# A change to a kernel

A Trainium2 kernel in raw Bass. Each change is traced through the code before it is run; then its result is given, and at the end why.

## The inputs

From the reference program:

~~~python
D_MODEL = 1024
BATCH = 1
SEQ = 2048
DEPTH = 1
DEC_BATCH = 8
DEC_SEQ = 16
PAST_LEN = 128
CHUNK = 64
D_MIX = D_MODEL
D_A = D_MIX // 2
D_B = D_MIX - D_A
N_GROUPS_A = 4
GROUP_DIM_A = D_A // N_GROUPS_A
GMLP_CHUNK = 128
N_HEADS_B = 8
HEAD_DIM_B = D_B // N_HEADS_B
LEFT_CHUNKS = 8
BAND = (LEFT_CHUNKS + 1) * CHUNK
MAX_REL = 128
N_REL = 2 * MAX_REL + 1
D_IN = 3 * D_A + 4 * D_B
ALPHA = (2 * DEPTH) ** 0.25
BETA = (8 * DEPTH) ** -0.25
LN_EPS = 1e-5
kernel_name = "hybrid_gmlp_bandattn_stream_step"
_drawn_inputs = setup_inputs
def setup_inputs(seed: int = 0) -> dict:
    key = jax.random.key(seed)
    ks = jax.random.split(key, 13)
    kv_past = min(LEFT_CHUNKS * CHUNK, PAST_LEN)
    def nrm(k, shape):
        return jax.random.normal(k, shape, jnp.float32)
    return {
        'x_prompt': nrm(ks[0], (BATCH, SEQ, D_MODEL)),
        'x_sample': nrm(ks[1], (DEC_BATCH, DEC_SEQ, D_MODEL)),
        'cache_k': nrm(ks[2], (DEPTH, DEC_BATCH, kv_past, N_HEADS_B, HEAD_DIM_B)),
        'cache_v': nrm(ks[3], (DEPTH, DEC_BATCH, kv_past, N_HEADS_B, HEAD_DIM_B)),
        'w_in': nrm(ks[4], (DEPTH, D_MODEL, D_IN)) * (D_MODEL ** -0.5),
        'w_sgu': nrm(ks[5], (DEPTH, N_GROUPS_A, GMLP_CHUNK, GMLP_CHUNK)) * (GMLP_CHUNK ** -0.5),
        'b_sgu': 1.0 + 0.1 * nrm(ks[6], (DEPTH, N_GROUPS_A, GMLP_CHUNK)),
        'ln_v_g': 1.0 + 0.1 * nrm(ks[7], (DEPTH, D_A)),
        'ln_v_b': 0.02 * nrm(ks[8], (DEPTH, D_A)),
        'rel_bias': 0.2 * nrm(ks[9], (DEPTH, N_HEADS_B, N_REL)),
        'w_out': nrm(ks[10], (DEPTH, D_MIX, D_MODEL)) * (D_MIX ** -0.5 * BETA),
        'ln_g': 1.0 + 0.1 * nrm(ks[11], (DEPTH, D_MODEL)),
        'ln_b': 0.02 * nrm(ks[12], (DEPTH, D_MODEL)),
    }
def setup_inputs(seed=0):
    import zlib
    import numpy as np
    out = dict(_drawn_inputs(seed))
    spreads = {}
    factors = {'b_sgu': 4.051, 'ln_v_b': 2.957, 'rel_bias': 8.0, 'ln_b': 2.906}
    for name, (base, spread) in spreads.items():
        noise = np.random.default_rng([zlib.crc32(name.encode()), seed]).standard_normal(out[name].shape)
        drawn = base * np.exp(spread * noise) if base else spread * noise
        out[name] = __import__('jax').numpy.asarray(drawn.astype(out[name].dtype))
    for name, factor in factors.items():
        out[name] = (out[name] * factor).astype(out[name].dtype)
    return out
~~~

## The kernel

This version passes the check below. Parts that the changes do not touch are left out, as marked.

~~~python
import numpy as np
import concourse.bass as bass
from concourse import mybir
from contextlib import ExitStack
P = 128
D = 1024
KC = D // P
SEQ = 2048
SB, SN = 8, 16
T = SEQ + SB * SN
TILES = T // P
PTILES = SEQ // P
GRP = 4
HD = 64
HEADS = 8
PAST = 128
SKEYS = PAST + SN
WIN = 640
CLIP = 128
REL = 6 * P
KEEP = 512
NGROUPS = 28
CHUNKS = [(0, 512), (512, 512), (1024, 384), (1408, 384), (1792, 384)]
NCH = len(CHUNKS)
ALPHA = 2.0 ** 0.25
EPS = 1e-5
QSCALE = -(HD ** -0.5)
MASKED = 3.0e38
GELU_GROUPS = [("u", 0), ("za", 0), ("va", 0), ("u", 1), ("za", 1), ("va", 1)]
PAIR_GROUPS = ["q", "k", "v", "z"]
LOOP_A = 2
LOOP_B = 4
def hybrid_stream_step(nc, x, w_all, w_sgu, b_sgu, ln_v_g, ln_v_b, rel_rev, ln_g, ln_b,
                       cache_k, cache_v, y_out, v_all, k_tail, gv_out):
    f32, f32r = mybir.dt.float32, mybir.dt.float32r
    ALU = mybir.AluOpType
    ACT = mybir.ActivationFunctionType
    ctx = ExitStack()
    with ctx:
        def dram(name, shape, dt=f32):
            return nc.dram_tensor(name, shape, dt).ap()
# ... lines 42 to 50 left out
        def sb(stack, name, shape, dt=f32):
            return stack.enter_context(nc.sbuf_tensor(name, shape, dt))
# ... lines 53 to 61 left out
def input_projection(nc, x, w_all, w_sgu, b_sgu, ln_v_g, ln_v_b, rel_rev, s_gate, s_va, s_q, s_k, s_z, s_y,
                     s_rel, s_skew, v_all, k_tail, gv_out, ident, qs, ks):
    f32, f32r = mybir.dt.float32, mybir.dt.float32r
    ALU = mybir.AluOpType
    ACT = mybir.ActivationFunctionType
    ctx = ExitStack()
    with ctx:
        def sb(name, shape, dt=f32):
            return ctx.enter_context(nc.sbuf_tensor(name, shape, dt))
        def sem(name):
            return ctx.enter_context(nc.semaphore(name))
# ... lines 73 to 99 left out
        bank = [ctx.enter_context(nc.psum_tensor(f"bank{c}", [P, 512], f32)) for c in range(NCH)]
        tg_ps = ctx.enter_context(nc.psum_tensor("tg_ps", [P, 512], f32))
        tv_ps = ctx.enter_context(nc.psum_tensor("tv_ps", [P, 512], f32))
        mix_ps = ctx.enter_context(nc.psum_tensor("mix_ps", [P, 512], f32))
# ... lines 104 to 147 left out
        N_A = LOOP_A * len(GELU_GROUPS)
        A_J, B_J = len(GELU_GROUPS), len(PAIR_GROUPS)
        XHALVES = 2 * TILES
# ... lines 151 to 157 left out
            def load_x(tile, s):
                sp.dma_start(x_in[s], x[bass.ts(tile, P), :]).then_inc(x_loaded[s], 16)
# ... lines 160 to 197 left out
            def load_gmlp(tile):
                sp.dma_start(va_t, s_va[:, :, bass.ts(tile, P)].rearrange("g c t -> c g t")).then_inc(va_loaded, 16)
                sp.dma_start(gate_t, s_gate[:, :, bass.ts(tile, P)].rearrange("g c t -> c g t")).then_inc(gate_loaded, 16)
# ... lines 201 to 204 left out
            def store_kn(c, p):
                t0, nt = ((1536, 2), (1792, 3))[c]
                sp.wait_ge(tv_copied, p * 7 + c + 2)
                sp.dma_start(k_tail[t0 - 1536:t0 - 1536 + nt * P, bass.ts(p, P)].rearrange("(n t) c -> t n c", t=P),
                             kn[:, 0:nt, :]).then_inc(kn_stored, 16)
            def store_vn(c, p):
                t0, n = CHUNKS[c]
                sp.wait_ge(tv_copied, p * 7 + c + 4)
                sp.dma_start(v_all[t0:t0 + n, bass.ts(p, P)].rearrange("(n t) c -> t n c", t=P),
                             st_b[c % 2][:, 0:n].rearrange("t (n c) -> t n c", c=P)).then_inc(st_b_stored[c % 2], 16)
# ... lines 215 to 252 left out
        def _(pool):
            nc.gpsimd.memset(minus_half[:], -0.5).then_inc(const_ready, 1)
            nc.gpsimd.memset(eps[:], EPS).then_inc(const_ready, 1)
            nc.gpsimd.memset(ident[:], 1.0).then_inc(const_ready, 1)
            nc.gpsimd.memset(st_b[0][:], 0.0).then_inc(zeroed, 1)
            nc.gpsimd.memset(vt[:], 0.0).then_inc(rel_filled, 1)
            pool.wait_ge(const_ready, 3)
            nc.gpsimd.affine_select(out=ident[:], in_=ident[:], compare_op=ALU.is_equal, fill=0.0, base=0,
                                    pattern=[[-1, P]], channel_multiplier=1).then_inc(const_ready, 1)
            for full, held, need in ((st_a[0], par_loaded, 64), (st_b[0], blocks_loaded, 16 * SB)):
                pool.wait_ge(held, need)
                v = full[:].rearrange("p (g s) -> p g s", g=GRP)
                nc.gpsimd.affine_select(out=v, in_=v, compare_op=ALU.is_ge, fill=0.0, base=0,
                                        pattern=[[0, GRP], [-1, P]], channel_multiplier=1).then_inc(const_ready, 1)
            def gmlp(n):
                pool.wait_ge(mv_ready, n + 1)
                nc.gpsimd.tensor_tensor(rstd[:], mv[:, 1:2], eps[:], ALU.add).then_inc(var_eps, 1)
                pool.wait_ge(var_eps, n + 1)
                nc.gpsimd.tensor_tensor(rstd[:], rstd[:], minus_half[:], ALU.pow).then_inc(rstd_ready, 1)
                pool.wait_ge(tg_read, n + 2)
                nc.gpsimd.tensor_tensor(vn, vn, lnvg[:], ALU.mult).then_inc(vn_step, 1)
                pool.wait_ge(vn_step, n + 1)
                nc.gpsimd.tensor_tensor(vn, vn, lnvb[:], ALU.add).then_inc(vn_ready, 1)
                pool.wait_ge(mix_read, n + 2)
                pool.wait_ge(gate_loaded, n * 16 + 16)
                nc.gpsimd.tensor_tensor(ya, ya, gate_t, ALU.mult).then_inc(ya_full, 1)
            with pool.Fori(0, TILES) as n:
                gmlp(n)
        @block.scalar
        def _(act):
            def load_w(n, s):
                act.dma_start(raw[s][:], w_all[n, :, :, :]).then_inc(raw_loaded[s], 16)
            def high_part(s, loads):
                act.wait_ge(raw_loaded[s], loads * 16)
                nc.scalar.activation(wh[s][:], raw[s][:], ACT.Copy).then_inc(wh_done, 1)
# ... lines 288 to 290 left out
            def x_high(n, b, tile):
                act.wait_ge(x_turned, n + 1)
                nc.scalar.activation(xh[:, 4 * (b % 2):4 * (b % 2) + 4, bass.ts(tile, P)],
                                     bank[b][:].rearrange("p (k t) -> p k t", k=4), ACT.Copy).then_inc(xh_done, 1)
# ... lines 295 to 299 left out
            def split(n, s, loads):
                act.wait_ge(w_ready, n)
                load_w(n + 1, 1 - s)
                high_part(s, loads)
            act.wait_ge(wt_turned, 2)
            with act.Fori(0, LOOP_A) as i:
                na = nb = 0
                for j, (kind, h) in enumerate(GELU_GROUPS):
                    for c, (t0, n) in enumerate(CHUNKS):
# ... lines 309 to 312 left out
                        elif kind == "za":
                            act.wait_ge(st_b_stored[nb % 2], i * 80 + 16 * (nb // 2) + 16)
                            nc.scalar.activation(st_b[nb % 2][:, 0:n], src, ACT.Tanh, scale=0.5).then_inc(act_read, 1)
                            nb += 1
                        else:
                            act.wait_ge(st_a_stored[na % 2], i * 80 + 16 * (na // 2) + 16)
                            nc.scalar.activation(st_a[na % 2][:, 0:n], src, ACT.Gelu).then_inc(evac[c], 1)
                            na += 1
                        if c == 1:
                            split(i * A_J + j + 1, (j + 1) % 2, i * (A_J // 2) + (j + 1) // 2 + 1)
            with act.Fori(0, LOOP_B) as p:
                for j, kind in enumerate(PAIR_GROUPS):
                    for c, (t0, n) in enumerate(CHUNKS):
# ... lines 326 to 328 left out
                        if kind in "qk":
# ... lines 330 to 333 left out
                            if kind == "k" and c == 3:
                                nc.scalar.activation(kf[:, 0:256], src[:, 128:384], ACT.Copy).then_inc(kf_full, 1)
                            if kind == "k" and c == 4:
                                nc.scalar.activation(ks[:, p, :], src[:, 256:384], ACT.Copy)
                                nc.scalar.activation(kf[:, 256:640], src, ACT.Copy).then_inc(kf_full, 1)
                            nc.scalar.activation(st_a[e % 2][:, 0:n].bitcast(f32r), src, ACT.Copy,
                                                 scale=scale).then_inc(act_read, 1)
                        elif kind == "v":
                            if c > 0:
                                act.wait_ge(tv_done, p * 7 + 2 + c)
                            nc.scalar.activation(vt[:, 0:n], src, ACT.Copy).then_inc(evac[c], 1)
                        else:
                            act.wait_ge(st_b_stored[e % 2], 160 + p * 160 + 16 * (e // 2) + 16)
                            nc.scalar.activation(st_b[e % 2][:, 0:n], src, ACT.Tanh, scale=0.5).then_inc(act_read, 1)
                        if c == 1:
                            split(N_A + p * B_J + j + 1, (j + 1) % 2, N_A // 2 + p * (B_J // 2) + (j + 1) // 2 + 1)
            act.wait_ge(raw_loaded[1], 16 * (NGROUPS // 2 + 1))
        @block.vector
        def _(dve):
# ... lines 353 to 356 left out
            def low_part(n, s):
                dve.wait_ge(wh_done, n + 1)
                nc.vector.tensor_tensor(wl[s][:], raw[s][:], wh[s][:].bitcast(f32), ALU.subtract).then_inc(w_ready, 1)
            low_part(0, 0)
            def x_low(n, b, tile):
                dve.wait_ge(xh_done, n + 1)
                at = (slice(None), slice(4 * (b % 2), 4 * (b % 2) + 4), bass.ts(tile, P))
                nc.vector.tensor_tensor(xl[at], bank[b][:].rearrange("p (k t) -> p k t", k=4),
                                        xh[at].bitcast(f32), ALU.subtract).then_inc(xbank_free, 1)
            with dve.Fori(0, PTILES // 2) as i:
                for b in range(4):
# ... lines 368 to 384 left out
            def silu_twice(n, c, st, handed):
                dve.wait_ge(act_read, handed)
                nc.vector.scalar_tensor_tensor(out=st, in0=st, scalar=1.0, in1=bank[c][:, 0:n], op0=ALU.add,
                                               op1=ALU.mult).then_inc(evac[c], 1)
# ... lines 389 to 401 left out
            def gmlp_stats(n):
                dve.wait_ge(tg_done, n + 1)
                nc.vector.bn_stats(stats[:], tg_ps[:]).then_inc(stats_ready, 1)
                dve.wait_ge(stats_ready, n + 1)
                dve.nop(nofuse=True)
                nc.vector.bn_aggr(mv[:], stats[:]).then_inc(mv_ready, 1)
            def gmlp_normalise(n):
                dve.wait_ge(rstd_ready, n + 1)
                nc.vector.tensor_scalar(vn, tg_ps[:], mv[:, 0:1], rstd[:], ALU.subtract, ALU.mult).then_inc(tg_read, 1)
            def gmlp_mixed(n, offset):
                dve.wait_ge(mix_done, n + 1)
                dve.wait_ge(ya_stored, n * 16 + 16)
                nc.vector.tensor_tensor(ya, mix_ps[:].rearrange("p (g t) -> p g t", g=GRP), offset[:],
                                        ALU.add).then_inc(mix_read, 1)
            def copy_kn(c, p):
                nt = (2, 3)[c]
                dve.wait_ge(tv_done, p * 7 + c + 1)
                dve.wait_ge(kn_stored, p * 32 + 16 * c + 16)
                nc.vector.tensor_copy(kn[:, 0:nt, :].rearrange("t n c -> t (n c)"),
                                      tv_ps[:, 0:nt * P]).then_inc(tv_copied, 1)
            def copy_vn(c, p):
                n = CHUNKS[c][1]
                dve.wait_ge(tv_done, p * 7 + 3 + c)
                dve.wait_ge(st_b_stored[c % 2], 160 + p * 160 + 16 * ((10 + c) // 2) + 16)
                nc.vector.tensor_copy(st_b[c % 2][:, 0:n], tv_ps[:, 0:n]).then_inc(tv_copied, 1)
# ... lines 427 to 460 left out
        def _(pe):
            pe.wait_ge(const_ready, 4)
            def turn_x(n, b, s):
                pe.wait_ge(xbank_free, n + 1)
                for k in range(4):
                    kc = 4 * (b % 2) + k
                    last = nc.tensor.transpose(bank[b][:, k * P:(k + 1) * P], x_in[s][:, kc * P:(kc + 1) * P], ident[:])
                last.then_inc(x_turned, 1)
            with pe.Fori(0, PTILES // 2) as i:
                for s in range(2):
# ... lines 471 to 476 left out
            for n, (src, dst) in enumerate(((st_a[0], tg_ps), (st_b[0], tv_ps))):
                pe.wait_ge(const_ready, 5 + n)
                for g in range(GRP):
                    last = nc.tensor.transpose(dst[:, g * P:(g + 1) * P], src[:, g * P:(g + 1) * P], ident[:])
                last.then_inc(wt_turned, 1)
            pe.wait_ge(wt_ready, 2)
            pe.wait_ge(xbank_free, XHALVES + 4)
            def project(n, c, s):
                t0, width = CHUNKS[c]
                if c == 0:
                    pe.wait_ge(w_ready, n + 1)
                pe.wait_ge(evac[c], n + 1)
                for kc in range(KC):
                    for a, (w, xx) in enumerate(((wh, xh), (wh, xl), (wl, xh))):
                        last = nc.tensor.matmul(bank[c][:, 0:width], w[s][:, kc, :], xx[:, kc, t0:t0 + width],
                                                start=kc == 0 and a == 0, stop=kc == KC - 1 and a == 2)
                last.then_inc(proj_done, 1)
            with pe.Fori(0, LOOP_A) as i:
                for j in range(A_J):
                    for c in range(NCH):
                        project(i * A_J + j, c, j % 2)
            def turn_va(n):
                pe.wait_ge(va_loaded, n * 16 + 16)
                pe.wait_ge(tg_read, n + 1)
                for g in range(GRP):
                    last = nc.tensor.transpose(tg_ps[:, g * P:(g + 1) * P], va_t[:, g, :], ident[:])
                last.then_inc(tg_done, 1)
            def mix(n, w):
                pe.wait_ge(vn_ready, n + 1)
                pe.wait_ge(mix_read, n + 1)
                for g in range(GRP):
                    last = nc.tensor.matmul(mix_ps[:, g * P:(g + 1) * P], vn[:, g * P:(g + 1) * P], w[:, g, :],
                                            start=True, stop=True)
                last.then_inc(mix_done, 1)
            def turn_k(c, p):
                pe.wait_ge(kf_full, p * 2 + c + 1)
                pe.wait_ge(tv_copied, p * 7 + c + 1)
                for n, t in enumerate(((0, 1), (2, 3, 4))[c]):
                    last = nc.tensor.transpose(tv_ps[:, n * P:(n + 1) * P], kf[:, t * P:(t + 1) * P], ident[:])
                last.then_inc(tv_done, 1)
            def turn_v(c, p):
                pe.wait_ge(evac[c], N_A + p * B_J + 2 + 2)
                pe.wait_ge(tv_copied, p * 7 + 3 + c)
                for n in range(CHUNKS[c][1] // P):
                    last = nc.tensor.transpose(tv_ps[:, n * P:(n + 1) * P], vt[:, n * P:(n + 1) * P], ident[:])
                last.then_inc(tv_done, 1)
            with pe.Fori(0, LOOP_B) as p:
                for j, kind in enumerate(PAIR_GROUPS):
# ... lines 525 to 541 left out
def skewed(s_skew, heads, queries, past, keys):
    first = WIN - 1 - past
    flat = s_skew.rearrange("h i m -> h (i m)")[heads, first:first + queries * REL]
    return flat.rearrange("h (i m) -> i h m", m=REL)[:, :, 0:keys]
def key_tiles(t):
    return min(t, 4) + 1
def turned_banks(t):
    return -(-2 * key_tiles(t) // 4)
def attention(nc, w_all, s_q, s_k, s_z, s_y, s_skew, v_all, ident, wo_h, wo_l):
    f32, f32r = mybir.dt.float32, mybir.dt.float32r
    ALU = mybir.AluOpType
    ACT = mybir.ActivationFunctionType
    ctx = ExitStack()
    with ctx:
        def sb(name, shape, dt=f32):
            return ctx.enter_context(nc.sbuf_tensor(name, shape, dt))
        def sem(name):
            return ctx.enter_context(nc.semaphore(name))
# ... lines 560 to 564 left out
        bias = sb("bias", [P, 2, WIN])
        prob = [sb(f"prob{s}", [P, WIN]) for s in range(4)]
        low = sb("low", [P, 4])
        den = sb("den", [P, 4])
        rden = sb("rden", [P, 4])
        pt = [sb(f"pt{s}", [P, 10, P]) for s in range(2)]
        yst = [sb(f"yst{s}", [P, 512]) for s in range(2)]
        raw_o = [sb(f"raw_o{s}", [P, KC, P]) for s in range(2)]
        s_ps = [ctx.enter_context(nc.psum_tensor(f"s_ps{h}", [P, 2, 512], f32)) for h in range(2)]
        pt_ps = [ctx.enter_context(nc.psum_tensor(f"pt_ps{h}", [P, 4, P], f32)) for h in range(2)]
        o_ps = [ctx.enter_context(nc.psum_tensor(f"o_ps{h}", [P, 512], f32)) for h in range(2)]
        chunk_loaded = [sem(f"chunk_loaded{c}") for c in range(4)]
        bias_loaded = sem("bias_loaded")
        masked = sem("masked")
        bias_ready = sem("bias_ready")
        scored = sem("scored")
        biased = sem("biased")
# ... lines 582 to 585 left out
        pt_copied = sem("pt_copied")
        pv_done = sem("pv_done")
        y_ready = sem("y_ready")
        y_stored = [sem(f"y_stored{s}") for s in range(2)]
        raw_o_loaded = [sem(f"raw_o_loaded{s}") for s in range(2)]
        wo_high = sem("wo_high")
        wo_done = sem("wo_done")
        CHUNK_DMAS = 8
        BANKS = [0]
        for t in range(PTILES):
            BANKS.append(BANKS[-1] + turned_banks(t))
        assert BANKS[-1] % 2 == 0
        PER = BANKS[-1]
        block = ctx.enter_context(nc.Block())
        @block.sync
        def _(sp):
            for s in range(2):
                sp.sem_inc(y_stored[s], 16)
            def load_bias(pair):
                sp.dma_start(bias_next[:], skewed(s_skew, bass.ts(pair, 2), P, WIN - P, WIN)).then_inc(bias_loaded, 16)
            def load_chunk(pair, c):
                at = slice(512 * c, 512 * c + 512)
                for part in range(2):
                    qsrc = s_q[part, pair, :, at].rearrange("(h d) t -> d h t", h=2)
                    for half in range(2):
                        sp.dma_start(q[64 * half:64 * half + 64, :, part, at].bitcast(f32), qsrc).then_inc(chunk_loaded[c], 16)
                    ksrc = s_k[part, pair, :, at].rearrange("(h d) t -> d h t", h=2)
                    sp.dma_start(k[64 * part:64 * part + 64, :, at].bitcast(f32), ksrc).then_inc(chunk_loaded[c], 16)
                sp.dma_start(v[:, 4 * c:4 * c + 4, :],
                             v_all[at, bass.ts(pair, P)].rearrange("(n t) c -> t n c", t=P)).then_inc(chunk_loaded[c], 16)
                sp.dma_start(z[:, at], s_z[pair, :, at]).then_inc(chunk_loaded[c], 16)
            def store_y(pair, c):
                sp.wait_ge(y_ready, pair * PTILES + 4 * c + 4 + 2)
                sp.dma_start(s_y[pair + GRP, :, 512 * c:512 * c + 512], yst[c % 2][:]).then_inc(y_stored[c % 2], 16)
            load_bias(0)
            for c in range(4):
                load_chunk(0, c)
            with sp.Fori(0, GRP - 1) as pair:
                sp.wait_ge(bias_ready, pair * 2 + 2)
                load_bias(pair + 1)
                store_y(pair, 0)
                store_y(pair, 1)
                load_chunk(pair + 1, 0)
                store_y(pair, 2)
                load_chunk(pair + 1, 1)
                store_y(pair, 3)
                load_chunk(pair + 1, 2)
                load_chunk(pair + 1, 3)
            for c in range(4):
                store_y(GRP - 1, c)
            for s in range(2):
                sp.wait_ge(y_stored[s], 16 + 16 * 2 * GRP)
        @block.scalar
        def _(act):
            def exponent(pair, t, h):
                n, s = key_tiles(t) * P, (2 * t + h) % 4
                act.wait_ge(biased, pair * 32 + 2 * t + h + 1 + 2)
                nc.scalar.activation(prob[s][:, 0:n], prob[s][:, 0:n], ACT.Exp, bias=low[:, s:s + 1],
                                     scale=-1.0, accum_out=den[:, s:s + 1]).then_inc(expd, 1)
            def copy_turned(pair, t, e):
                m = min(4, 2 * key_tiles(t) - 4 * e)
                act.wait_ge(pv_done, pair * PTILES + t + 1)
                act.wait_ge(turned, pair * PER + BANKS[t] + e + 1)
                nc.scalar.activation(pt[t % 2][:, 4 * e:4 * e + m, :],
                                     pt_ps[(BANKS[t] + e) % 2][:, 0:m, :], ACT.Copy).then_inc(pt_copied, 1)
            with act.Fori(0, GRP) as pair:
                act.wait_ge(wo_done, pair * 2 + 2)
                for s in range(2):
                    act.dma_start(raw_o[s][:], w_all[pair * 2 + (NGROUPS + s), :, :, :]).then_inc(raw_o_loaded[s], 16)
                for step in range(PTILES + 1):
                    if step < PTILES:
                        exponent(pair, step, 0)
                    for e in range(turned_banks(step - 1) if step >= 1 else 0):
                        copy_turned(pair, step - 1, e)
                        if e == 0 and step < PTILES:
                            exponent(pair, step, 1)
                    if step == 0:
                        exponent(pair, step, 1)
                for s in range(2):
                    act.wait_ge(raw_o_loaded[s], pair * 16 + 16)
                    nc.scalar.activation(wo_h[:, :, bass.ts(pair * 2 + s, P)], raw_o[s][:], ACT.Copy).then_inc(wo_high, 1)
        @block.vector
        def _(dve):
            dve.sem_inc(biased, 2)
            dve.sem_inc(pt_copied, 2)
            dve.sem_inc(y_ready, 2)
            dve.sem_inc(wo_done, 2)
            def add_bias(pair, t, h):
                n, s = key_tiles(t) * P, (2 * t + h) % 4
                dve.wait_ge(scored, pair * 32 + 2 * t + h + 1)
                dve.nop(nofuse=True)
                if n > 512:
                    src = s_ps[h][:, :, 0:WIN // 2]
                    out, b = (a.rearrange("p (a b) -> p a b", a=2) for a in (prob[s][:], bias[:, h, :]))
                else:
                    src, out, b = s_ps[h][:, 0, 0:n], prob[s][:, 0:n], bias[:, h, WIN - n:WIN]
                nc.vector.tensor_tensor_reduce(out=out, in0=src, in1=b, scale=1.0, scalar=MASKED,
                                               op0=ALU.add, op1=ALU.min, accum_out=low[:, s:s + 1]).then_inc(biased, 1)
            def normalise(pair, t, h):
                n, s = key_tiles(t) * P, (2 * t + h) % 4
                dve.wait_ge(expd, pair * 32 + 2 * t + h + 1)
                nc.vector.reciprocal(rden[:, s:s + 1], den[:, s:s + 1]).then_inc(rden_ready, 1)
                dve.wait_ge(rden_ready, pair * 32 + 2 * t + h + 1)
                nc.vector.tensor_scalar(prob[s][:, 0:n], prob[s][:, 0:n], rden[:, s:s + 1], None,
                                        ALU.mult).then_inc(normed, 1)
            def gate(pair, t):
                c = t // 4
                if t % 4 == 0:
                    dve.wait_ge(y_stored[c % 2], pair * 32 + 16 * (c // 2) + 16)
                dve.wait_ge(pv_done, pair * PTILES + t + 1 + 2)
                nc.vector.scalar_tensor_tensor(
                    out=yst[c % 2][:, (t % 4) * P:(t % 4 + 1) * P], in0=o_ps[t % 2][:, 0:P], scalar=0.5,
                    in1=z[:, t * P:(t + 1) * P], op0=ALU.mult, op1=ALU.mult).then_inc(y_ready, 1)
            nc.vector.memset(bias[HD:P, :, 0:HD], MASKED).then_inc(masked, 1)
            nc.vector.memset(bias[0:HD, :, WIN - HD:WIN], MASKED).then_inc(masked, 1)
            dve.wait_ge(masked, 2)
            with dve.Fori(0, GRP) as pair:
                dve.wait_ge(bias_loaded, pair * 16 + 16)
                nc.vector.tensor_copy(bias[0:HD, :, 0:WIN - HD], bias_next[0:HD, :, 0:WIN - HD]).then_inc(bias_ready, 1)
                nc.vector.tensor_copy(bias[HD:P, :, HD:WIN], bias_next[HD:P, :, HD:WIN]).then_inc(bias_ready, 1)
                dve.wait_ge(bias_ready, pair * 2 + 2)
                for step in range(PTILES + 2):
                    if 1 <= step <= PTILES:
                        normalise(pair, step - 1, 1)
                    if step >= 2:
                        gate(pair, step - 2)
                    if step < PTILES:
                        for h in range(2):
                            add_bias(pair, step, h)
                        normalise(pair, step, 0)
                for s in range(2):
                    dve.wait_ge(wo_high, pair * 2 + s + 1)
                    at = (slice(None), slice(None), bass.ts(pair * 2 + s, P))
                    nc.vector.tensor_tensor(wo_l[at], raw_o[s][:], wo_h[at].bitcast(f32), ALU.subtract).then_inc(wo_done, 1)
        @block.tensor
        def _(pe):
            pe.sem_inc(pv_done, 2)
            def scores(pair, t):
                k0, n = (t + 1 - key_tiles(t)) * P, key_tiles(t) * P
                halves = [(0, 0, n)] if n <= 512 else [(0, 0, n // 2), (1, n // 2, n // 2)]
                if t % 4 == 0:
                    pe.wait_ge(chunk_loaded[t // 4], (pair + 1) * (16 * CHUNK_DMAS))
                for h in range(2):
                    pe.wait_ge(biased, pair * 32 + 2 * t + h + 1)
                    for b, at, m in halves:
                        for part in range(2):
                            last = nc.tensor.matmul(s_ps[h][:, b, 0:m], q[:, h, part, t * P:(t + 1) * P],
                                                    k[:, h, k0 + at:k0 + at + m], start=part == 0, stop=part == 1)
                    last.then_inc(scored, 1)
            def turn(pair, t, e):
                if e == 0:
                    pe.wait_ge(normed, pair * 32 + 2 * t + 2)
                pe.wait_ge(pt_copied, pair * PER + BANKS[t] + e + 1)
                for i in range(4 * e, min(4 * e + 4, 2 * key_tiles(t))):
                    b, h = i // 2, i % 2
                    last = nc.tensor.transpose(pt_ps[(BANKS[t] + e) % 2][:, i - 4 * e, :],
                                               prob[(2 * t + h) % 4][:, b * P:(b + 1) * P], ident[:])
                last.then_inc(turned, 1)
            def weigh(pair, t, blocks):
                nk = key_tiles(t)
                if 0 in blocks:
                    pe.wait_ge(pt_copied, pair * PER + BANKS[t + 1] + 2)
                    pe.wait_ge(y_ready, pair * PTILES + t + 1)
                for b in blocks:
                    for h in range(2):
                        last = nc.tensor.matmul(o_ps[t % 2][64 * h:64 * h + 64, 0:P],
                                                v[:, t + 1 - nk + b, 64 * h:64 * h + 64], pt[t % 2][:, 2 * b + h, :],
                                                start=b == 0, stop=b == nk - 1, skip_group_check=True)
                if nk - 1 in blocks:
                    last.then_inc(pv_done, 1)
            with pe.Fori(0, GRP) as pair:
                for step in range(PTILES + 2):
                    if step < PTILES:
                        scores(pair, step)
                    banks = turned_banks(step - 1) if 1 <= step <= PTILES else 0
                    nk = key_tiles(step - 2) if step >= 2 else 0
                    first = nk // 2
                    if first:
                        weigh(pair, step - 2, range(first))
                    for e in range(min(banks, 2)):
                        turn(pair, step - 1, e)
                    if nk:
                        weigh(pair, step - 2, range(first, nk))
                    if banks == 3:
                        turn(pair, step - 1, 2)
def output_projection(nc, x, ln_g, ln_b, cache_k, cache_v, s_z, s_y, s_skew, v_all, y_out, ident, qs, ks, wo_h, wo_l):
    f32, f32r = mybir.dt.float32, mybir.dt.float32r
    ALU = mybir.AluOpType
    ACT = mybir.ActivationFunctionType
    ctx = ExitStack()
    with ctx:
        def sb(name, shape, dt=f32):
            return ctx.enter_context(nc.sbuf_tensor(name, shape, dt))
        def sem(name):
            return ctx.enter_context(nc.semaphore(name))
# ... lines 781 to 805 left out
        out_ps = [ctx.enter_context(nc.psum_tensor(f"out_ps{b}", [P, 512], f32)) for b in range(4)]
        kt_ps = ctx.enter_context(nc.psum_tensor("kt_ps", [P, GRP, P], f32))
        ss_ps = ctx.enter_context(nc.psum_tensor("ss_ps", [P, 512], f32))
        spt_ps = ctx.enter_context(nc.psum_tensor("spt_ps", [P, 4, P], f32))
        so_ps = ctx.enter_context(nc.psum_tensor("so_ps", [P, 512], f32))
# ... lines 811 to 844 left out
        def _(sp):
            for s in range(2):
                sp.sem_inc(r_stored[s], 16)
            def load_y(tile, s):
                sp.dma_start(yr[s][:], s_y[:, :, bass.ts(tile, P)].rearrange("k c t -> c k t")).then_inc(y_loaded[s], 16)
            def load_x(tile, s):
                sp.dma_start(xt[s][:], x[bass.ts(tile, P), :]).then_inc(xt_loaded[s], 16)
            def load_stream(b):
                sp.dma_start(kc[:], cache_k[b, :, :]).then_inc(kv_loaded, 16)
                sp.dma_start(vc[:], cache_v[b, :, :]).then_inc(kv_loaded, 16)
                sp.dma_start(vnew[:], v_all[bass.ds(b * SN + SEQ, SN), :]).then_inc(kv_loaded, 16)
            def store_tile(tile, s, count):
                sp.wait_ge(r_ready, count)
                sp.dma_start(y_out[bass.ts(tile, P), :], r[s][:]).then_inc(r_stored[s], 16)
            for s in range(2):
                load_y(s, s)
                load_x(s, s)
            load_stream(0)
            sp.dma_start(gain[:], ln_g.partition_broadcast(P)).then_inc(par_loaded, 16)
            sp.dma_start(offset[:], ln_b.partition_broadcast(P)).then_inc(par_loaded, 16)
            sp.dma_start(zs[:], s_z[:, :, SEQ:T].rearrange("g c t -> c g t")).then_inc(z_loaded, 16)
            for h in range(HEADS):
                src = skewed(s_skew, slice(h, h + 1), SN, PAST, SKEYS)[:, 0, :]
                sp.dma_start(sbias[h * SN:(h + 1) * SN, :], src).then_inc(sbias_loaded, 16)
            with sp.Fori(0, SB - 1) as i:
                for s in range(2):
                    sp.wait_ge(y_split, i * 2 + s + 1)
                    load_y(i * 2 + 2 + s, s)
                for s in range(2):
                    sp.wait_ge(out_read, i * 4 + 2 * s + 2 + 4)
                    load_x(i * 2 + 2 + s, s)
                    store_tile(i * 2 + s, s, i * 2 + s + 1)
                    if s == 0:
                        sp.wait_ge(ys_ready, i * 2 + 2)
                        load_stream(i + 1)
            sp.wait_ge(ys_ready, 2 * SB)
            sp.dma_start(s_y[GRP:2 * GRP, :, SEQ:T].rearrange("g c t -> c g t"), ys[:]).then_inc(ys_stored, 16)
            sp.wait_ge(ys_stored, 16)
            sp.wait_ge(y_split, PTILES - 1)
            load_y(TILES - 1, 0)
            sp.wait_ge(out_read, 2 * (PTILES - 1) + 4)
            load_x(TILES - 1, 0)
            store_tile(PTILES - 2, 0, PTILES - 1)
            store_tile(PTILES - 1, 1, PTILES)
            store_tile(TILES - 1, 0, TILES)
            sp.wait_ge(r_stored[0], 16 * (SB + 2))
            sp.wait_ge(r_stored[1], 16 * (SB + 1))
        @block.gpsimd
        def _(pool):
            nc.gpsimd.memset(minus_half[:], -0.5).then_inc(const_ready, 1)
            nc.gpsimd.memset(eps[:], EPS).then_inc(const_ready, 1)
            nc.gpsimd.memset(qd[:], 0.0).then_inc(const_ready, 1)
            pool.wait_ge(const_ready, 3)
            pool.wait_ge(par_loaded, 32)
            def finish(n, s):
                pool.wait_ge(mv_ready, n + 1)
                nc.gpsimd.tensor_tensor(rstd[:], mv[:, 1:2], eps[:], ALU.add).then_inc(var_eps, 1)
                pool.wait_ge(var_eps, n + 1)
                nc.gpsimd.tensor_tensor(rstd[:], rstd[:], minus_half[:], ALU.pow).then_inc(rstd_ready, 1)
                pool.wait_ge(centred, n + 1)
                nc.gpsimd.tensor_tensor(r[s][:], r[s][:], gain[:], ALU.mult).then_inc(gained, 1)
                pool.wait_ge(gained, n + 1)
                nc.gpsimd.tensor_tensor(r[s][:], r[s][:], offset[:], ALU.add).then_inc(r_ready, 1)
            with pool.Fori(0, SB) as i:
                for s in range(2):
                    finish(i * 2 + s, s)
            finish(PTILES, 0)
        @block.scalar
        def _(act):
            def high(n, s, loads):
                act.wait_ge(y_loaded[s], loads)
                act.wait_ge(out_done, n * 2 + 2)
                nc.scalar.activation(yh[s][:], yr[s][:], ACT.Copy).then_inc(y_high, 1)
            def stream(i, stage):
                if stage == 0:
                    act.wait_ge(kc_turned, i + 1)
                    nc.scalar.activation(kt[:, :, 0:PAST], kt_ps[:], ACT.Copy).then_inc(kt_ready, 1)
                if stage == 1:
                    act.wait_ge(s_biased, i + 1)
                    nc.scalar.activation(sprob[:], sprob[:], ACT.Exp, bias=slow[:], scale=-1.0,
                                         accum_out=sden[:]).then_inc(s_expd, 1)
                if stage == 2:
                    act.wait_ge(s_turned, i + 1)
                    nc.scalar.activation(spt[:, 0, :], spt_ps[:, 0, :], ACT.Copy).then_inc(s_pt, 1)
                    nc.scalar.activation(spt[0:SN, 1, :], spt_ps[0:SN, 1, :], ACT.Copy).then_inc(s_pt, 1)
            high(0, 0, 16)
            with act.Fori(0, SB) as i:
                stream(i, 0)
                high(i * 2 + 1, 1, i * 16 + 16)
                stream(i, 1)
                stream(i, 2)
                high(i * 2 + 2, 0, i * 16 + 32)
        @block.vector
        def _(dve):
            dve.sem_inc(out_read, 4)
            def low(n, s):
                dve.wait_ge(y_high, n + 1)
                nc.vector.tensor_tensor(yl[s][:], yr[s][:], yh[s][:].bitcast(f32), ALU.subtract).then_inc(y_split, 1)
            def residual(n, s, h, loads, stores):
                dve.wait_ge(out_done, n * 2 + h + 1 + 4)
                if h == 0:
                    dve.wait_ge(xt_loaded[s], loads)
                    dve.wait_ge(r_stored[s], stores)
                at = slice(512 * h, 512 * h + 512)
                nc.vector.scalar_tensor_tensor(out=r[s][:, at], in0=xt[s][:, at], scalar=ALPHA, in1=out_ps[2 * s + h][:],
                                               op0=ALU.mult, op1=ALU.add).then_inc(out_read, 1)
                dve.wait_ge(out_read, n * 2 + h + 1 + 4)
                nc.vector.bn_stats(stats[:, h, :], r[s][:, at]).then_inc(half_stats, 1)
            def centre(n, s):
                dve.wait_ge(half_stats, n * 2 + 2)
                dve.nop(nofuse=True)
                nc.vector.bn_aggr(mv[:], stats[:].rearrange("p h n -> p (h n)")).then_inc(mv_ready, 1)
                dve.wait_ge(rstd_ready, n + 1)
                nc.vector.tensor_scalar(r[s][:], r[s][:], mv[:, 0:1], rstd[:], ALU.subtract, ALU.mult).then_inc(centred, 1)
            def stream(i, stage):
                at = bass.ts(i, SN)
                if stage == 0:
                    nc.vector.tensor_copy(kt[:, :, PAST:SKEYS], ks[:, :, at]).then_inc(q_ready, 1)
                    nc.vector.tensor_copy(qd[0:HD, :, 0:SN], qs[0:HD, :, at]).then_inc(q_ready, 1)
                    nc.vector.tensor_copy(qd[HD:P, :, SN:2 * SN], qs[HD:P, :, at]).then_inc(q_ready, 1)
                if stage == 1:
                    dve.wait_ge(s_scored, i + 1)
# ... lines 967 to 974 left out
                if stage == 3:
                    dve.wait_ge(s_weighed, i + 1)
                    o = so_ps[:, 0:GRP * 2 * SN].rearrange("p (g t) -> p g t", g=GRP)
                    for h in range(2):
                        rows = slice(HD * h, HD * h + HD)
                        nc.vector.scalar_tensor_tensor(out=ys[rows, :, at], in0=o[rows, :, SN * h:SN * h + SN], scalar=0.5,
                                                       in1=zs[rows, :, at], op0=ALU.mult, op1=ALU.mult).then_inc(ys_ready, 1)
            dve.wait_ge(const_ready, 3)
            dve.wait_ge(sbias_loaded, 16 * HEADS)
# ... lines 984 to 1001 left out
        def _(pe):
            pe.sem_inc(out_done, 4)
            def project(n, s, h):
                if h == 0:
                    pe.wait_ge(y_split, n + 1)
                pe.wait_ge(out_read, n * 2 + h + 1)
                for c in range(KC):
                    for a, (y, w) in enumerate(((yh, wo_h), (yh, wo_l), (yl, wo_h))):
                        last = nc.tensor.matmul(out_ps[2 * s + h][:], y[s][:, c, :], w[:, c, 512 * h:512 * h + 512],
                                                start=c == 0 and a == 0, stop=c == KC - 1 and a == 2)
                last.then_inc(out_done, 1)
            def stream(i, stage):
                if stage == 0:
                    pe.wait_ge(kv_loaded, i * 48 + 48)
                    for p in range(GRP):
                        last = nc.tensor.transpose(kt_ps[:, p, :], kc[:, p * P:(p + 1) * P], ident[:])
                    last.then_inc(kc_turned, 1)
                if stage == 1:
                    pe.wait_ge(kt_ready, i + 1)
                    pe.wait_ge(q_ready, i * 3 + 3)
                    for p in range(GRP):
                        last = nc.tensor.matmul(ss_ps[2 * SN * p:2 * SN * (p + 1), 0:SKEYS], qd[:, p, :], kt[:, p, :],
                                                start=True, stop=True)
                    last.then_inc(s_scored, 1)
                if stage == 2:
                    pe.wait_ge(s_normed, i + 1)
                    nc.tensor.transpose(spt_ps[:, 0, :], sprob[:, 0:PAST], ident[:])
                    nc.tensor.transpose(spt_ps[0:SN, 1, :], sprob[:, PAST:SKEYS], ident[:]).then_inc(s_turned, 1)
                if stage == 3:
                    pe.wait_ge(s_pt, i * 2 + 2)
                    for p in range(GRP):
                        cols = slice(2 * SN * p, 2 * SN * (p + 1))
                        nc.tensor.matmul(so_ps[:, cols], vc[:, p * P:(p + 1) * P], spt[:, 0, cols], start=True, stop=False)
                        last = nc.tensor.matmul(so_ps[:, cols], vnew[:, p * P:(p + 1) * P], spt[0:SN, 1, cols],
                                                start=False, stop=True)
                    last.then_inc(s_weighed, 1)
            with pe.Fori(0, SB) as i:
                for e in range(4):
                    stream(i, e)
                    project(i * 2 + e // 2, e // 2, e % 2)
            for h in range(2):
                project(PTILES, 0, h)
# ... lines 1044 to 1047 left out
    first = [base[kind] + (2 * i + h) * P for i in range(LOOP_A) for kind, h in GELU_GROUPS]
# ... lines 1049 to 1061 left out
def kernel(x_prompt, x_sample, cache_k, cache_v, w_in, w_sgu, b_sgu, ln_v_g, ln_v_b, rel_bias, w_out, ln_g, ln_b):
# ... lines 1063 to 1067 left out
    args = {n: nc.dram_tensor(n, a.shape, mybir.dt.from_np(a.dtype), kind="ExternalInput").ap()
            for n, a in arrays.items()}
    outs = {"y_out": (T, D), "v_all": (T, HEADS * HD), "k_tail": (T - SEQ + KEEP, HEADS * HD), "gv_out": (SB * SN, 512)}
    for n, shape in outs.items():
        args[n] = nc.dram_tensor(n, shape, mybir.dt.float32, kind="ExternalOutput").ap()
# ... lines 1073 to 1081 left out
~~~

## The check

Each version is built for the chip and then run in the instruction-level simulator with its race detector on. The run must end, and the outputs must be finite and agree with the reference within bounds. A version can fail by a data race, a semaphore race, a deadlock, NaN or inf, wrong values, a read of memory that it has not written, or a refusal by the build. The simulator fills memory that was never written with NaN and refuses most reads of bytes that still belong to an earlier tile.

## Change 1, to the kernel above

~~~diff
--- before.py
+++ after.py
@@ -570,8 +570,9 @@
         pt = [sb(f"pt{s}", [P, 10, P]) for s in range(2)]
         yst = [sb(f"yst{s}", [P, 512]) for s in range(2)]
         raw_o = [sb(f"raw_o{s}", [P, KC, P]) for s in range(2)]
-        s_ps = [ctx.enter_context(nc.psum_tensor(f"s_ps{h}", [P, 2, 512], f32)) for h in range(2)]
-        pt_ps = [ctx.enter_context(nc.psum_tensor(f"pt_ps{h}", [P, 4, P], f32)) for h in range(2)]
+        s_ps = ctx.enter_context(nc.psum_tensor("s_ps", [P, 3 * 512], f32))
+        window = [512 - WIN // 2 + WIN * h for h in range(2)]
+        pt_ps = [ctx.enter_context(nc.psum_tensor(f"pt_ps{e}", [P, 4, P], f32)) for e in range(3)]
         o_ps = [ctx.enter_context(nc.psum_tensor(f"o_ps{h}", [P, 512], f32)) for h in range(2)]
         chunk_loaded = [sem(f"chunk_loaded{c}") for c in range(4)]
         bias_loaded = sem("bias_loaded")
@@ -594,7 +595,7 @@
         BANKS = [0]
         for t in range(PTILES):
             BANKS.append(BANKS[-1] + turned_banks(t))
-        assert BANKS[-1] % 2 == 0
+        assert BANKS[-1] % 3 == 0
         PER = BANKS[-1]
         block = ctx.enter_context(nc.Block())
         @block.sync
@@ -647,7 +648,7 @@
                 act.wait_ge(pv_done, pair * PTILES + t + 1)
                 act.wait_ge(turned, pair * PER + BANKS[t] + e + 1)
                 nc.scalar.activation(pt[t % 2][:, 4 * e:4 * e + m, :],
-                                     pt_ps[(BANKS[t] + e) % 2][:, 0:m, :], ACT.Copy).then_inc(pt_copied, 1)
+                                     pt_ps[(BANKS[t] + e) % 3][:, 0:m, :], ACT.Copy).then_inc(pt_copied, 1)
             with act.Fori(0, GRP) as pair:
                 act.wait_ge(wo_done, pair * 2 + 2)
                 for s in range(2):
@@ -655,31 +656,25 @@
                 for step in range(PTILES + 1):
                     if step < PTILES:
                         exponent(pair, step, 0)
-                    for e in range(turned_banks(step - 1) if step >= 1 else 0):
-                        copy_turned(pair, step - 1, e)
-                        if e == 0 and step < PTILES:
-                            exponent(pair, step, 1)
-                    if step == 0:
                         exponent(pair, step, 1)
+                    if step >= 1:
+                        for e in range(turned_banks(step - 1)):
+                            copy_turned(pair, step - 1, e)
                 for s in range(2):
                     act.wait_ge(raw_o_loaded[s], pair * 16 + 16)
                     nc.scalar.activation(wo_h[:, :, bass.ts(pair * 2 + s, P)], raw_o[s][:], ACT.Copy).then_inc(wo_high, 1)
         @block.vector
         def _(dve):
             dve.sem_inc(biased, 2)
-            dve.sem_inc(pt_copied, 2)
+            dve.sem_inc(pt_copied, 3)
             dve.sem_inc(y_ready, 2)
             dve.sem_inc(wo_done, 2)
             def add_bias(pair, t, h):
                 n, s = key_tiles(t) * P, (2 * t + h) % 4
                 dve.wait_ge(scored, pair * 32 + 2 * t + h + 1)
                 dve.nop(nofuse=True)
-                if n > 512:
-                    src = s_ps[h][:, :, 0:WIN // 2]
-                    out, b = (a.rearrange("p (a b) -> p a b", a=2) for a in (prob[s][:], bias[:, h, :]))
-                else:
-                    src, out, b = s_ps[h][:, 0, 0:n], prob[s][:, 0:n], bias[:, h, WIN - n:WIN]
-                nc.vector.tensor_tensor_reduce(out=out, in0=src, in1=b, scale=1.0, scalar=MASKED,
+                nc.vector.tensor_tensor_reduce(out=prob[s][:, 0:n], in0=s_ps[:, window[h] + WIN - n:window[h] + WIN],
+                                               in1=bias[:, h, WIN - n:WIN], scale=1.0, scalar=MASKED,
                                                op0=ALU.add, op1=ALU.min, accum_out=low[:, s:s + 1]).then_inc(biased, 1)
             def normalise(pair, t, h):
                 n, s = key_tiles(t) * P, (2 * t + h) % 4
@@ -705,14 +700,13 @@
                 nc.vector.tensor_copy(bias[HD:P, :, HD:WIN], bias_next[HD:P, :, HD:WIN]).then_inc(bias_ready, 1)
                 dve.wait_ge(bias_ready, pair * 2 + 2)
                 for step in range(PTILES + 2):
-                    if 1 <= step <= PTILES:
-                        normalise(pair, step - 1, 1)
-                    if step >= 2:
-                        gate(pair, step - 2)
                     if step < PTILES:
                         for h in range(2):
                             add_bias(pair, step, h)
-                        normalise(pair, step, 0)
+                        for h in range(2):
+                            normalise(pair, step, h)
+                    if step >= 2:
+                        gate(pair, step - 2)
                 for s in range(2):
                     dve.wait_ge(wo_high, pair * 2 + s + 1)
                     at = (slice(None), slice(None), bass.ts(pair * 2 + s, P))
@@ -722,15 +716,17 @@
             pe.sem_inc(pv_done, 2)
             def scores(pair, t):
                 k0, n = (t + 1 - key_tiles(t)) * P, key_tiles(t) * P
-                halves = [(0, 0, n)] if n <= 512 else [(0, 0, n // 2), (1, n // 2, n // 2)]
                 if t % 4 == 0:
                     pe.wait_ge(chunk_loaded[t // 4], (pair + 1) * (16 * CHUNK_DMAS))
                 for h in range(2):
                     pe.wait_ge(biased, pair * 32 + 2 * t + h + 1)
-                    for b, at, m in halves:
-                        for part in range(2):
-                            last = nc.tensor.matmul(s_ps[h][:, b, 0:m], q[:, h, part, t * P:(t + 1) * P],
-                                                    k[:, h, k0 + at:k0 + at + m], start=part == 0, stop=part == 1)
+                    begin, end = window[h] + WIN - n, window[h] + WIN
+                    cut = min(end, (begin // 512 + 1) * 512)
+                    for a, b in ((begin, cut), (cut, end)):
+                        for part in range(2 if b > a else 0):
+                            last = nc.tensor.matmul(s_ps[:, a:b], q[:, h, part, t * P:(t + 1) * P],
+                                                    k[:, h, k0 + a - begin:k0 + b - begin],
+                                                    start=part == 0, stop=part == 1)
                     last.then_inc(scored, 1)
             def turn(pair, t, e):
                 if e == 0:
@@ -738,36 +734,28 @@
                 pe.wait_ge(pt_copied, pair * PER + BANKS[t] + e + 1)
                 for i in range(4 * e, min(4 * e + 4, 2 * key_tiles(t))):
                     b, h = i // 2, i % 2
-                    last = nc.tensor.transpose(pt_ps[(BANKS[t] + e) % 2][:, i - 4 * e, :],
+                    last = nc.tensor.transpose(pt_ps[(BANKS[t] + e) % 3][:, i - 4 * e, :],
                                                prob[(2 * t + h) % 4][:, b * P:(b + 1) * P], ident[:])
                 last.then_inc(turned, 1)
-            def weigh(pair, t, blocks):
+            def weigh(pair, t):
                 nk = key_tiles(t)
-                if 0 in blocks:
-                    pe.wait_ge(pt_copied, pair * PER + BANKS[t + 1] + 2)
-                    pe.wait_ge(y_ready, pair * PTILES + t + 1)
-                for b in blocks:
+                pe.wait_ge(pt_copied, pair * PER + BANKS[t + 1] + 3)
+                pe.wait_ge(y_ready, pair * PTILES + t + 1)
+                for b in range(nk):
                     for h in range(2):
                         last = nc.tensor.matmul(o_ps[t % 2][64 * h:64 * h + 64, 0:P],
                                                 v[:, t + 1 - nk + b, 64 * h:64 * h + 64], pt[t % 2][:, 2 * b + h, :],
                                                 start=b == 0, stop=b == nk - 1, skip_group_check=True)
-                if nk - 1 in blocks:
-                    last.then_inc(pv_done, 1)
+                last.then_inc(pv_done, 1)
             with pe.Fori(0, GRP) as pair:
                 for step in range(PTILES + 2):
                     if step < PTILES:
                         scores(pair, step)
-                    banks = turned_banks(step - 1) if 1 <= step <= PTILES else 0
-                    nk = key_tiles(step - 2) if step >= 2 else 0
-                    first = nk // 2
-                    if first:
-                        weigh(pair, step - 2, range(first))
-                    for e in range(min(banks, 2)):
-                        turn(pair, step - 1, e)
-                    if nk:
-                        weigh(pair, step - 2, range(first, nk))
-                    if banks == 3:
-                        turn(pair, step - 1, 2)
+                    if step >= 2:
+                        weigh(pair, step - 2)
+                    if 1 <= step <= PTILES:
+                        for e in range(turned_banks(step - 1)):
+                            turn(pair, step - 1, e)
 def output_projection(nc, x, ln_g, ln_b, cache_k, cache_v, s_z, s_y, s_skew, v_all, y_out, ident, qs, ks, wo_h, wo_l):
     f32, f32r = mybir.dt.float32, mybir.dt.float32r
     ALU = mybir.AluOpType
~~~

### Trace

1. The diff in order.
- `s_ps` becomes one `[P, 1536]` PSUM tensor with `window` offsets, and `pt_ps` grows from two banks to three.
- The assertion and the `pt_ps` index in `copy_turned` become modulo 3.
- ACT issues both `exponent` calls of a step, then all of `copy_turned(step-1)`.
- The `pt_copied` seed goes from 2 to 3.
- `add_bias` reads a flat window of `s_ps`.
- The DVE order becomes add, add, normalise, normalise, gate.
- `scores` cuts at the 512 boundary.
- `turn` is modulo 3, and `weigh` is whole with `+ 3`.
- The PE order becomes scores, weigh, turn.

2. PSUM space. A row of `s_ps` is 1536 × 4 = 6144 bytes, three banks. `pt_ps` takes three and `o_ps` two. Eight banks of 2 KiB are used, as before (4 + 2 + 2), so it fits.

3. Addresses. `window = [192, 832]`. The range is `window[h] + WIN - n` to `window[h] + WIN`, so h=0 always ends at 832 and h=1 at 1472.
- t=0, n=128: h0 704..832, h1 1344..1472.
- t=2, n=384: h0 448..832, h1 1088..1472.
- t=3, n=512: h0 320..832, h1 960..1472.
- t≥4, n=640: h0 192..832, h1 832..1472.

The columns of the two heads never overlap. The bank edges are 512 and 1024. At t≤2, h0 is in banks 0 and 1 and h1 in bank 2 alone. From t=3, h1 also has columns in bank 1: 960..1024 at t=3, 832..1024 from t=4.

4. Matmul legality. `cut = min(end, (begin // 512 + 1) * 512)` gives at t=4 the pieces 192..512, 512..832 for h0 and 832..1024, 1024..1472 for h1. Each stays inside one bank and is at most 512 wide. At t=0 the second piece is empty and `range(0)` skips it. The key offset `k0 + a - begin` follows the piece. Each operand is legal, and the DVE instruction has one PSUM input.

5. Does h1's `start` in bank 1 destroy h0's scores? The Trainium skill's PSUM page says that a first matmul clears written-bits over the whole bank, not data. h0's two-part group has already been issued in full before h1 starts, and matmuls complete in program order, so no later accumulation relies on the cleared bits. Values survive.

6. Who orders h1's writes against the DVE read of h0? `scores` waits `biased >= pair*32 + 2*t + h + 1`, and `biased` is seeded with 2. For pair 0, t=3, h=1 the wait is 8, met after six adds, the sixth being `add_bias(2,1)`. `add_bias(3,0)` is the seventh and is not awaited. It starts on `scored >= 7`, which the last matmul of `scores(3,0)` raises. PE goes straight on to `s_ps[:, 960:1024]` in bank 1 while DVE reads 320..832, of which 512..832 is bank 1. No semaphore stands between them. Both span all 128 partitions, so every quadrant is shared.

7. The other direction at t=4, h=0: the wait is `biased >= 9`, seven adds, the last being `add_bias(3,0)`. `add_bias(3,1)` is the eighth and may still be reading 960..1024 in bank 1 while PE writes 512..832 there. In a middle trip, t=10, h=1 needs 22, twenty adds, so `add_bias(10,0)` is again free to read bank 1 under PE's write to 832..1024. The same holds at t=15 and in each pair. The old code gave each head its own two banks, so the one-head lead in these waits was sufficient there. The PSUM page states that different addresses in one bank and quadrant still collide between TensorE and VectorE and must be guarded by bank. This is therefore a real unordered bank conflict.

8. Could another chain close it? Between `scores(3,0)` and `scores(3,1)` PE has only the `biased` wait; `chunk_loaded` is taken only at `t % 4 == 0`, before the head loop. `dve.nop(nofuse=True)` is on the other side and orders nothing on PE. The gap stays open.

9. Ring of `pt_ps`. `turned_banks` gives 1, 1, 2, 2, then 3 twelve times: PER = 42, divisible by 3. `turn` waits `BANKS[t]+e+1` with seed 3, so copy number `BANKS[t]+e-2` has finished, which is the prior user of that slot. `weigh(t)` waits `BANKS[t+1]+3`, all copies of t. These counts agree.

10. Deadlock. At PE step s, `weigh(s-2)` needs copies of s-2, made in ACT step s-1 after exponents of s-1, which need scores already issued at PE step s-1. `turn(s-1)` needs normalise of s-1, done in DVE step s-1 before `gate(s-3)`. That gate needs `weigh(s-3)` from PE step s-1. `weigh(t)` needs `y_ready` t+1, hence `gate(t-2)`, which is earlier. No cycle appears; steps 16 and 17 drain in the same order.

11. Reuse of `prob`. `add_bias(t,h)` overwrites the slot of t-2. It waits `scored` of t, and `scores(t)` is issued after `turn(t-2)` in PE step t-1; matmuls complete in order, so the reads are finished. For `den`, `exponent(t)` follows `biased` of t, which DVE issues after `normalise(t-2)` has passed its `rden_ready` wait, so the reciprocal has read it. `rden_ready` counts run 2t+1, 2t+2 in the new order too.

12. Reloads. `load_chunk(pair+1, 0)` follows gate 7, hence `weigh(7)` and, before it on PE, `scores(9)`; later tiles do not use chunk 0. This closes.

13. Weighing. Slots, counts and shapes hold. The packed bank 1 leaves PE writes and DVE reads of one bank unordered from t=3 of the first pair, on any schedule as far as the waits go. Values would likely come out right if only byte overlap were examined, which is the remaining chance of a pass. The forecast is a PSUM bank conflict reported as a data race.

Verdict before the run: it fails with a data race (chance of passing: 14 in 100).

### Result

The version failed with a data race.

~~~text
PsumBankConflict: PSUM bank conflict (core 0): DVE READ(s_ps) and the earlier PE WRITE(s_ps) both use PSUM bank 1, partitions 0-31, and nothing orders them: the earlier instruction is PE instruction #3756 and engine DVE is only synchronized with PE instructions through #3754.
Prior Instruction I-4090 :  PE Matmult out=[dt.float32@s_ps_set+960:[[1536, 128], [1, 64]]] in=[dt.float32r@k_set+2048:[[4096, 128], [1, 64]], dt.float32r@q_set+6528:[[8192, 128], [1, 128]]] start_tensor_calc=False stop_tensor_calc=True tile_size=(128, 128) tile_position=(0, 0) 
Current Instruction I-3693 : DVE TENSOR_TENSOR_REDUCE_ADD_MIN out=[dt.float32@prob2_set:[[640, 128], [1, 512]], dt.float32@low_set+2:[[4, 128], [1, 1]]] in=[dt.float32@s_ps_set+320:[[1536, 128], [1, 512]], dt.float32@bias_set+128:[[1280, 128], [1, 512]], 300000000000000000000000000000000000000, 1] isa_opcode=174 verify=True op_name=TENSOR_TENSOR_REDUCE_ADD_MIN rd1_en=True subdim=0 shape=CustomDveShape.TTSS imm2=0.0 row=1 perf_max=0 stateful=False 
~~~

## Trying a fix

Step 6 found it: `add_bias(3,0)` reads `s_ps` 320..832 while `scores(3,1)` writes 960..1024, both in bank 1; DVE is synchronized through PE #3754, the write is #3756. One repair is to make each head's matmuls await the preceding head's add, which covers step 7's direction too.

~~~diff
--- before.py
+++ after.py
@@ -720,5 +720,5 @@
                     pe.wait_ge(chunk_loaded[t // 4], (pair + 1) * (16 * CHUNK_DMAS))
                 for h in range(2):
-                    pe.wait_ge(biased, pair * 32 + 2 * t + h + 1)
+                    pe.wait_ge(biased, pair * 32 + 2 * t + h + 2)
                     begin, end = window[h] + WIN - n, window[h] + WIN
                     cut = min(end, (begin // 512 + 1) * 512)
~~~

With the seed of 2, the new count means all `2*t + h` earlier adds of the pair have finished, so no DVE read of bank 1 is open when PE writes it, across pairs too. The first wait is met by the seed. `add_bias(t,0)` needs only earlier PE work besides `scores(t,0)`, so no cycle appears. The three-bank layout and the ring stay. A fault hidden in the new issue order remains the main risk. Chance of passing: 90 in 100.

The patched version passed the check.

The run confirms that ordering each head behind the preceding add removes the conflict; the patched version was not run on a chip. It over-orders: "each head's matmuls" is too wide, since only pieces in bank 1 need the longer wait, and PE's one-head lead over DVE goes. The longer wait could stand before those pieces alone, with the old wait kept before the rest and h=1's bank 2 piece issued first (not run). "needs only earlier PE work" is false: `add_bias(0,0)` also follows `bias_loaded`, and from t=1 `add_bias(t,0)` follows `normalise(t-1,1)`, which awaits ACT's `expd`.

## Why change 1 failed

The rule is on the Trainium skill's PSUM page: TensorE and VectorE on one bank and quadrant at the same time collide, even at disjoint columns. Before the change `s_ps[h]` gave each head its own two banks, so a wait that covered the same head's previous tile sufficed. By that page, if the accesses overlap in time, a chip raises `PSUM_COLLISION` and colliding readers mostly get wrong data (not run).

The trace in hindsight. Steps 6 and 7 decided it, and their counts hold: a wait of 8 gives six adds, 9 gives seven, 22 gives twenty. The failing run stopped at step 6's case; step 7's later tiles were not reached in it, and the one changed wait in the patched version orders them too.

In step 3 this is false: "At t≤2, h0 is in banks 0 and 1"; 704..832 at t=0 and 576..832 at t=1 lie in bank 1 alone, and only t=2 (448..832) touches both. Nothing rests on it.

The patched version keeps the three-bank ring and the new issue order, and its pass agrees with them, though with the longer wait in place. Step 13's guess that values would come out right was not tested.

To carry over. When two PSUM buffers that different engines access are packed so that they share a bank and quadrant, recount each wait against the other buffer's accesses too, because a wait sized for one buffer's own reuse need not order its neighbour.
